# A change to a kernel

A Trainium2 kernel in Tile. Each change is traced through the code before it is run; then its result is given, and at the end why.

## The inputs

From the reference program:

~~~python
D_MODEL = 1024
BATCH = 1
SEQ = 128
DEPTH = 2
DEC_BATCH = 1
DEC_SEQ = 512
PAST_LEN = 128
GRID_W = 64
POS_BASE = 10000.0
EPS = 1e-6
N_MOD = 9
D_FF = 2816
N_HEADS_A = 16
HEAD_DIM_A = 64
D_INNER_A = N_HEADS_A * HEAD_DIM_A
N_GROUPS_A = 2
D_STATE = 128
CONV_A = 5
SSD_CHUNK = 128
D_XBC = D_INNER_A + 2 * N_GROUPS_A * D_STATE
POOL_WINDOWS = (2, 4, 8, 16)
N_POOL_GROUPS = len(POOL_WINDOWS)
POOL_GROUP_DIM = 128
D_POOL = N_POOL_GROUPS * POOL_GROUP_DIM
D_IN_EVEN = D_INNER_A + D_XBC + 2 * N_HEADS_A + D_POOL
D_OUT_EVEN = D_INNER_A + D_POOL
N_HEADS_C = 8
MLP_CHUNK = 128
D_C = 1024
HEAD_DIM_C = D_C // N_HEADS_C
D_D = 1024
CONV_D = 31
D_IN_ODD = 2 * D_C + 2 * D_D
D_OUT_ODD = D_C + D_D
N_EVEN = (DEPTH + 1) // 2
N_ODD = DEPTH // 2
kernel_name = 'hybrid_ssd_pool_gmlp_conformer_diffusion_step'
_first_inputs = setup_inputs
_narrow_inputs = setup_inputs
~~~

The reference program's inputs, by name, type and shape:

~~~text
x_prompt: float32 [1, 128, 1024]
x_sample: float32 [1, 512, 1024]
c: float32 [1, 1024]
state_ssd: float32 [1, 1, 2, 16, 64, 128]
c_ctx: float32 [1024]
w_mod: float32 [2, 1024, 9216]
b_mod: float32 [2, 9216]
norm_g: float32 [2, 3, 1024]
ffn_w_gate: float32 [2, 2, 1024, 2816]
ffn_w_up: float32 [2, 2, 1024, 2816]
ffn_w_down: float32 [2, 2, 2816, 1024]
ev_w_in: float32 [1, 1024, 3104]
ev_conv_w: float32 [1, 5, 1536]
ev_conv_b: float32 [1, 1536]
ev_dt_bias: float32 [1, 2, 16]
ev_a_log: float32 [1, 2, 16]
ev_d_skip: float32 [1, 16]
ev_ssd_norm_g: float32 [1, 1024]
ev_pool_w: float32 [1, 4, 128, 128]
ev_pool_scale: float32 [1, 512]
ev_w_out: float32 [1, 1536, 1024]
od_w_in: float32 [1, 1024, 4096]
od_v_ln_g: float32 [1, 1024]
od_v_ln_b: float32 [1, 1024]
od_sp_w: float32 [1, 8, 128, 128]
od_sp_b: float32 [1, 8, 128]
od_dw_w: float32 [1, 31, 1024]
od_dw_b: float32 [1, 1024]
od_cn_g: float32 [1, 1024]
od_cn_b: float32 [1, 1024]
od_w_out: float32 [1, 2048, 1024]
final_norm_g: float32 [1024]
~~~

## The kernel

This version passes the check below. Parts that the changes do not touch are left out, as marked.

~~~python
from contextlib import ExitStack
import numpy as np
import concourse.bass as bass
import concourse.bacc as bacc
import concourse.tile as tile
from concourse import mybir
from concourse.bass_utils import run_bass_kernel_spmd
F32 = mybir.dt.float32
F32R = mybir.dt.float32r
AF = mybir.ActivationFunctionType
ALU = mybir.AluOpType
PSUM = bass.MemoryType.PSUM
P = 128
D = 1024
KC = 8
T = 640
TH = 320
NP_TOK = 128
NCH = 5
DFF = 2816
NJ = 22
DEPTH = 2
# ... lines 23 to 31 stand in the diff
CONV_A = 5
CONV_D = 31
A, B = 0, 1
SL = (slice(0, TH), slice(TH, T))
SEGS = (((0, 128, 1), (128, 320, 0)), ((320, 640, 0),))
CV = {}
_o = 0
for _n, _w in (("b_mod", 2 * 72), ("norm_g", 2 * 3 * 8), ("final_g", 8), ("ev_cw", 5 * 12), ("ev_cb", 12),
               ("ssd_g", 8), ("pool_s", 4), ("dskip", 8), ("dw_w", 31 * 8), ("dw_b", 8), ("cn_g", 8),
               ("cn_b", 8), ("vln_g", 8), ("vln_b", 8)):
# ... lines 42 to 44 left out
def build(tc, ap):
    nc = tc.nc
    V, S, TE, G = nc.vector, nc.scalar, nc.tensor, nc.gpsimd
    ctx = ExitStack()
    with ctx:
        ctx.enter_context(tc.manual_schedule(engines={mybir.EngineType.PE}))
        cpool = ctx.enter_context(tc.tile_pool(name="consts", bufs=1))
        wpool = ctx.enter_context(tc.tile_pool(name="weights", bufs=1))
        spool = ctx.enter_context(tc.tile_pool(name="slabs", bufs=24))
        tpool = ctx.enter_context(tc.tile_pool(name="temps", bufs=8))
        pspool = ctx.enter_context(tc.tile_pool(name="psum", bufs=8, space=PSUM))
        state = {"pool": None, "ctx": None, "raw": None}
        uid = [0]
        def nm(p):
            uid[0] += 1
            return f"{p}_{uid[0]}"
# ... lines 61 to 73 stand in the diff
            return tpool.tile([P, cols], dt, tag="t", name=nm("tmp"))
        def psum(cols=512):
            return pspool.tile([P, cols], F32, tag="ps", name=nm("ps"))
        cv = cpool.tile([P, NCV], F32, name="cv")
        cst = cpool.tile([P, 3, P], F32, name="cst")
# ... lines 79 to 84 stand in the diff
        G.memset(ones_1, 1.0)
        G.memset(eps_t, EPS)
        def cvc(name, i):
            o = CV[name] + i
            return cv[:, o:o + 1]
        units = {}
        plan = []
        def add_unit(key, src, n, m):
            units[key] = (src, n, m)
            plan.append(key)
        for L in range(DEPTH):
            def ffn_units(f):
                for gi, (j0, j1) in enumerate(GROUPS):
# ... lines 98 to 111 left out
            else:
# ... lines 113 to 115 left out
                for q in range(2):
                    for kp in range(4):
                        add_unit(("ov", q, kp), ap["wov"][q, kp], 2, 512)
                for j in range(8):
                    add_unit(("ou", j), ap["woi"][j], 8, 128)
                for m in range(8):
                    add_unit(("ooc", m), ap["woo"][m, :, 0:8 * P], 8, 128)
                for m in range(8):
                    add_unit(("ood", m), ap["woo"][m, :, 8 * P:16 * P], 8, 128)
            ffn_units(1)
        loaded = {}
        wpos = [0]
# ... lines 128 to 141 stand in the diff
                wpos[0] += 1
        index = {k: i for i, k in enumerate(plan)}
        def W(key):
            prefetch(index[key] + LOOK)
            return loaded[key]
        mst = {}
        def open_mod():
            mst["ctx"] = ExitStack()
            mst["pool"] = mst["ctx"].enter_context(tc.tile_pool(name=nm("modw"), bufs=1, side="right",
                                                                reuse_waits="tile"))
            mst["crow"] = [mst["pool"].tile([P, D], F32, tag=f"crow{i}", name=nm("crow")) for i in range(2)]
            for i, t in enumerate(mst["crow"]):
                nc.scalar.dma_start(out=t, in_=ap["cc"][i].partition_broadcast(P))
                S.activation(out=t, in_=t, func=AF.Silu)
        def close_mod():
            mst["ctx"].close()
        def mod_items():
            for L in range(DEPTH):
                for idxs in ((0, 1), (2,), (3, 4), (5,), (6, 7), (8,)):
                    if L == 0 and idxs == (0, 1):
                        continue
                    for c in range(KC):
                        for idx in idxs:
                            yield L, idx, c
# ... lines 166 to 172 stand in the diff
                V.tensor_tensor_reduce(out=junk, in0=w, in1=mst["crow"][cond], scale=1.0,
                                       scalar=cvc("b_mod", L * 72 + idx * KC + c), op0=ALU.mult, op1=ALU.add,
                                       accum_out=mod[:, L, idx, c, cond:cond + 1])
            m = mod[:, L, idx, c, :]
            if idx in (1, 4, 7):
                V.tensor_scalar(out=m, in0=m, scalar1=1.0, scalar2=cvc("norm_g", (L * 3 + idx // 3) * 8 + c),
                                op0=ALU.add, op1=ALU.mult)
            elif idx in (2, 8):
                V.tensor_scalar(out=m, in0=m, scalar1=0.5, scalar2=None, op0=ALU.mult)
            done.add((L, idx, c))
        def pump(n):
            for _ in range(n):
                it = next(items, None)
# ... lines 186 to 194 left out
        acc = [None, None]
        def stats(H, src):
            sq = tmp()
            S.activation(out=sq, in_=src, func=AF.Square)
            if acc[H] is None:
                acc[H] = sq
            else:
                V.tensor_add(acc[H], acc[H], sq)
        def finish(H):
            ps = psum()
            TE.matmul(ps[:, :TH], lhsT=ones_d, rhs=acc[H], start=True, stop=True)
            rs = tmp()
            S.activation(out=rs, in_=ps[:, :TH], func=AF.Sqrt, bias=eps_t)
            V.reciprocal(rs, rs)
            acc[H] = None
            return rs
# ... lines 211 to 213 left out
        def apply_mod(H, c, rs, L, isc, ish, hnh, hnl):
            t = tmp()
            o = SL[H].start
            for (a, b, cond) in SEGS[H]:
                V.scalar_tensor_tensor(out=t[:, a - o:b - o], in0=x[c][:, a:b], scalar=mcol(L, isc, c, cond),
                                       in1=rs[:, a - o:b - o], op0=ALU.mult, op1=ALU.mult)
                S.activation(out=hnh[c][:, a:b], in_=t[:, a - o:b - o], func=AF.Identity,
                             bias=mcol(L, ish, c, cond))
                V.scalar_tensor_tensor(out=hnl[c][:, a:b], in0=t[:, a - o:b - o], scalar=mcol(L, ish, c, cond),
                                       in1=hnh[c][:, a:b], op0=ALU.add, op1=ALU.subtract)
        def mm3(ps, wh, wl, xh, xl, start, stop):
            TE.matmul(ps, lhsT=wh, rhs=xh, start=start, stop=False)
            TE.matmul(ps, lhsT=wh, rhs=xl, start=False, stop=False)
            TE.matmul(ps, lhsT=wl, rhs=xh, start=False, stop=stop)
        def run_units(H, keys, hnh, hnl, kouter=False, mid=None):
            pss = []
            ws = []
            for key in keys:
                ws.append(W(key))
                pss.append(psum())
# ... lines 234 to 240 stand in the diff
                        one(i, k)
                    if mid and k in mid:
                        mid[k]()
            else:
                for i in range(len(keys)):
                    for k in range(8):
                        one(i, k)
            return pss
        def x_update(H, m, ps, L, gidx):
            o = SL[H].start
            for (a, b, cond) in SEGS[H]:
                V.scalar_tensor_tensor(out=x[m][:, a:b], in0=ps[:, a - o:b - o], scalar=mcol(L, gidx, m, cond),
                                       in1=x[m][:, a:b], op0=ALU.mult, op1=ALU.add)
        def out_task(H, m, key, sh, sl, L, gidx, last):
            wh, wl = W(key)
# ... lines 256 to 262 stand in the diff
        def out_phase(keys, sh, sl, L, gidx, last, nxt=None, lag=3):
            if not last:
                for m in range(8):
                    for H in (A, B):
                        out_task(H, m, keys[m], sh, sl, L, gidx, False)
                return None
            seq = []
            for i in range(8 + lag):
                if i < 8:
                    seq.append((A, i))
                if i >= lag:
                    seq.append((B, i - lag))
# ... lines 275 to 300 stand in the diff
        def startup(keys):
            sctx = ExitStack()
            sp = sctx.enter_context(tc.tile_pool(name="startup", bufs=1, side="right"))
            ccol = sp.tile([P, 2 * KC], F32, name="ccol")
            nc.scalar.dma_start(out=ccol, in_=ap["ccol"])
# ... lines 306 to 333 left out
            def block(b):
# ... lines 335 to 343 left out
                for q in range(4):
                    TE.matmul(pt[:, 2 * q:2 * q + 2], lhsT=r[:, q * P:(q + 1) * P], rhs=msel, start=True, stop=True)
                for q in range(2):
                    c = 2 * b + q
                    V.tensor_scalar(out=mod[:, 0, 0, c, :], in0=pt[:, 2 * q:2 * q + 2], scalar1=cvc("b_mod", c),
                                    scalar2=None, op0=ALU.add)
                    m = mod[:, 0, 1, c, :]
                    V.tensor_scalar(out=m, in0=pt[:, 4 + 2 * q:6 + 2 * q], scalar1=cvc("b_mod", KC + c), scalar2=1.0,
                                    op0=ALU.add, op1=ALU.add)
                    V.tensor_scalar(out=m, in0=m, scalar1=cvc("norm_g", c), scalar2=None, op0=ALU.mult)
            rs = {}
            rs[A] = finish(A)
            rs[B] = finish(B)
            hnh = [slab(F32R) for _ in range(KC)]
            hnl = [slab(F32R) for _ in range(KC)]
            ws = [W(k) for k in keys]
            pss = {H: [psum() for _ in keys] for H in (A, B)}
            for b in range(4):
                block(b)
                for c in (2 * b, 2 * b + 1):
                    for H in (A, B):
                        apply_mod(H, c, rs[H], 0, 1, 0, hnh, hnl)
# ... lines 366 to 372 stand in the diff
        def ffn(L, f, prev):
            isc, ish, ig = (1, 0, 2) if f == 0 else (7, 6, 8)
            keys = [[("g", L, f, j), ("u", L, f, j)] for j in range(NJ)]
            hh, hl = {}, {}
            def post(H, j, pg, pu):
                if j not in hh:
                    hh[j] = slab(F32R, "p")
                    hl[j] = slab(F32R, "p")
                sg = tmp()
                S.activation(out=sg, in_=pg[:, :TH], func=AF.Silu)
                V.tensor_mul(sg, sg, pu[:, :TH])
# ... lines 384 to 390 stand in the diff
                for H in (A, B):
                    pu, = run_units(H, keys[1][1:], hnh, hnl)
# ... lines 393 to 399 stand in the diff
                post(A, 1, pa[2], pa[3])
                pb = run_units(B, keys[0] + keys[1], hnh, hnl, kouter=True)
                post(B, 0, pb[0], pb[1])
                post(B, 1, pb[2], pb[3])
            for gi, (j0, j1) in enumerate(GROUPS):
                for j in range(max(j0, 2), j1):
                    for H in (A, B):
                        pg, pu = run_units(H, keys[j], hnh, hnl)
                        post(H, j, pg, pu)
                    pump(3 if (L, f) == (0, 0) else 2)
                if gi < len(GROUPS) - 1:
# ... lines 411 to 413 left out
            def last(nxt):
                j0, j1 = GROUPS[-1]
                out_phase([("d", L, f, len(GROUPS) - 1, m) for m in range(8)], [hh[j] for j in range(j0, j1)],
                          [hl[j] for j in range(j0, j1)], L, ig, True, nxt)
            return last
        def c5(t):
            return t.rearrange("p (c t) -> p c t", t=P)
        def psum5():
            return ((psum(), 0, 3), (psum(), 3, 5))
        def ps5_at(ps, c, rows=slice(0, P)):
            t, c0, _ = ps[0] if c < 3 else ps[1]
            return t[rows, (c - c0) * P:(c - c0 + 1) * P]
        def even(prev):
            first = [("ei", "dt"), ("ei", 0), ("ei", 1), ("ei", 2)]
# ... lines 428 to 434 stand in the diff
            def pad_tile(n, zeros):
                t = ph.tile([P, n], F32, tag="s", name=nm("pad"))
                for a, b in zeros:
                    G.memset(t[:, a:b], 0.0)
                return t
            def fill(H, ps, pad, p0, s0):
                o = SL[H].start
                for (a, b, cond) in SEGS[H]:
                    d = a + p0 if cond == 1 else a - P + s0
                    S.copy(pad[:, d:d + b - a], ps[:, a - o:b - o])
# ... lines 445 to 448 left out
            def conv_post(H, u, ps):
# ... lines 450 to 454 left out
                pad = pads.pop(u)
                ci = u + 8 if u < 4 else u - 4
                ac = ph.tile([P, 642], F32, tag="s", name=nm("cacc"))
# ... lines 458 to 471 left out
            def pool_post(H, u, ps):
# ... lines 473 to 478 left out
                pad = pads.pop(u)
                cur = pad
                lo, hi = 0, 664
                sh = 1
                for step in range(g + 1):
                    nx = ph.tile([P, 664], F32, tag="s", name=nm("pl"))
                    if step == 0:
                        V.tensor_add(nx[:, 1:664], pad[:, 0:663], pad[:, 1:664])
                        lo, hi = 1, 664
                    else:
                        V.tensor_add(nx[:, lo + sh:hi - sh], cur[:, lo:hi - 2 * sh], cur[:, lo + 2 * sh:hi])
                        lo, hi = lo + sh, hi - sh
# ... lines 491 to 498 left out
            def pool_mm(g):
                yph[g] = slab(F32R)
                ypl[g] = slab(F32R)
                for H in (A, B):
                    ps = psum()
                    TE.matmul(ps[:, :TH], lhsT=poolw[:, g, :], rhs=pooled[g][:, SL[H]], start=True, stop=True)
                    t = tmp()
                    S.activation(out=t, in_=ps[:, :TH], func=AF.Copy, scale=cvc("pool_s", g))
                    split(t, yph[g][:, SL[H]], ypl[g][:, SL[H]])
# ... lines 508 to 522 left out
            wst = big("wst", [P, NCH, 32])
# ... lines 524 to 526 left out
            def dt_chain():
                ps = psum()
                pv = ps[:, :160].rearrange("p (c h) -> p c h", h=32)
# ... lines 530 to 534 left out
                bias = hrow[:, 0:1, :].to_broadcast([P, NCH, 32])
# ... lines 536 to 548 left out
            def cum_chain():
# ... lines 550 to 558 left out
                pv = pc[:, :160].rearrange("p (c h) -> p c h", h=32)
# ... lines 560 to 580 left out
            def b_chain(g):
                ps = psum5()
                for c in range(NCH):
                    TE.matmul(ps5_at(ps, c), lhsT=bc[g][:, c * P:(c + 1) * P], rhs=ident, start=True, stop=True)
                btok[g] = slab(F32, "p")
                for t, c0, c1 in ps:
                    S.copy(btok[g][:, c0 * P:c1 * P], t[:, :(c1 - c0) * P])
            def score_chain(g):
                ps = psum5()
                for c in range(NCH):
                    TE.matmul(ps5_at(ps, c), lhsT=bc[g][:, c * P:(c + 1) * P], rhs=bc[2 + g][:, c * P:(c + 1) * P],
                              start=True, stop=True)
                sle[g], sge[g] = slab(F32, "p"), slab(F32, "p")
                for t, c0, c1 in ps:
                    n = c1 - c0
                    for dst, tri in ((sle[g], tri_le), (sge[g], tri_ge)):
                        V.tensor_mul(c5(dst)[:, c0:c1, :], c5(t[:, :n * P]),
                                     tri[:, None, :].to_broadcast([P, n, P]))
            dt_post(A, pa[0])
            for i in range(3):
                conv_post(A, i, pa[1 + i])
            pb = run_units(B, first, hnh, hnl, kouter=True)
            dt_post(B, pb[0])
# ... lines 604 to 610 stand in the diff
                    conv_post(H, u, ps)
                if u in side:
                    side[u]()
            def z_task(H, j):
                def f():
                    ps, = run_units(H, [("ei", 12 + j)], hnh, hnl)
                    if H == A:
                        z[j] = slab(F32, "p")
                    S.activation(out=z[j][:, SL[H]], in_=ps[:, :TH], func=AF.Silu)
                return f
            def pool_task(H, g):
                def f():
                    ps, = run_units(H, [("ei", 20 + g)], hnh, hnl)
                    pool_post(H, 20 + g, ps)
                return f
            fillers = [z_task(H, j) for j in range(8) for H in (A, B)]
            fillers += [pool_task(H, g) for g in range(4) for H in (A, B)]
            def fill_one():
                if fillers:
                    fillers.pop(0)()
            xt, hf, hb, yps = {}, {}, {}, {}
            def tr_part(j):
                hf[j], hb[j] = slab(F32, "p"), slab(F32, "p")
                nc.sync.dma_start(out=hf[j][:, P:2 * P], in_=ap["st"][0, :, j * P:(j + 1) * P])
                nc.sync.dma_start(out=hb[j][:, 4 * P:5 * P], in_=ap["st"][1, :, j * P:(j + 1) * P])
                ps = psum5()
                for c in range(NCH):
                    TE.matmul(ps5_at(ps, c), lhsT=xs[j][:, c * P:(c + 1) * P], rhs=ident, start=True, stop=True)
                xt[j] = slab(F32, "p")
                for t, c0, c1 in ps:
                    S.copy(xt[j][:, c0 * P:c1 * P], t[:, :(c1 - c0) * P])
            def st_part(j):
                g = j // 4
                pst = []
                for d, cs in ((0, (0, 1, 2, 3)), (1, (0, 2, 3, 4))):
                    xw = slab(F32, "p")
                    w = wst[:, :, 16 * d + 2 * j:16 * d + 2 * j + 2]
                    V.tensor_mul(xw.rearrange("p (c h q) -> p c h q", c=NCH, h=2),
                                 xt[j].rearrange("p (c h q) -> p c h q", c=NCH, h=2),
                                 w[:, :, :, None].to_broadcast([P, NCH, 2, 64]))
                    p = psum()
                    for i, c in enumerate(cs):
                        TE.matmul(p[:, i * P:(i + 1) * P], lhsT=btok[g][:, c * P:(c + 1) * P],
                                  rhs=xw[:, c * P:(c + 1) * P], start=True, stop=True)
                    pst.append(p)
                fin = ph.tile([P, 2, P], F32, tag="fin", name=nm("fin"), bufs=1)
                for d in range(2):
                    S.copy(fin[:, d, :], pst[d][:, 0:P])
                nc.sync.dma_start(out=ap["ns"][:, :, j * P:(j + 1) * P].rearrange("d n q -> n d q"), in_=fin)
                for i in range(3):
                    for e in range(2):
# ... lines 662 to 664 left out
                        V.scalar_tensor_tensor(out=c5(hf[j])[:, c + 1, q], in0=c5(hf[j])[:, c, q],
# ... lines 666 to 672 left out
            def head_part(h):
# ... lines 674 to 693 left out
                for c in range(NCH):
                    S.activation(out=c5(Gm)[:, c, :], in_=c5(sge[g])[:, c, :], func=AF.Copy,
                                 scale=dt[:, c, 16 + h:17 + h])
# ... lines 697 to 701 left out
            def y_part(j):
                yp = psum5()
                for c in range(NCH):
                    for w in range(3 if c > 0 else 1):
                        for e in range(2):
                            q = slice(e * 64, e * 64 + 64)
                            Gm, ctf, ctb = heads[2 * j + e]
                            l, r = ((xt[j], Gm), (hf[j], ctf), (hb[j], ctb))[w]
                            TE.matmul(ps5_at(yp, c, q), lhsT=c5(l)[:, c, q], rhs=c5(r)[:, c, :],
                                      start=(w == 0), stop=(w == 2 or c == 0))
                for t, c0, c1 in yp:
                    sl = slice(c0 * P, c1 * P)
                    V.scalar_tensor_tensor(out=xs[j][:, sl], in0=xs[j][:, sl], scalar=cvc("dskip", j),
                                           in1=t[:, :(c1 - c0) * P], op0=ALU.mult, op1=ALU.add)
                    V.tensor_mul(z[j][:, sl], z[j][:, sl], xs[j][:, sl])
                for H in (A, B):
                    stats(H, z[j][:, SL[H]])
            tr_part(0)
            fill_one()
            st_part(0)
            head_part(0)
            fill_one()
            for j in range(8):
                head_part(2 * j + 1)
                fill_one()
                if j < 7:
                    tr_part(j + 1)
                if j == 3:
                    b_chain(1)
                fill_one()
                if j < 7:
                    st_part(j + 1)
                    if j == 3:
                        score_chain(1)
                    head_part(2 * j + 2)
                y_part(j)
            while len(fillers) > 2:
                fill_one()
            rs_y = [finish(A), finish(B)]
            for g in range(3):
                pool_mm(g)
            while fillers:
                fill_one()
            pool_mm(3)
            eop_tasks = [(H, m) for m in range(8) for H in (A, B)]
            for H, m in eop_tasks:
                out_task(H, m, eop[m], [yph[g] for g in range(4)], [ypl[g] for g in range(4)], 0, 5, False)
            yah, yal = [], []
            for j in range(8):
                yah.append(slab(F32R, "p"))
                yal.append(slab(F32R, "p"))
            for H in (A, B):
                for j in range(8):
                    t = tmp()
                    V.scalar_tensor_tensor(out=t, in0=z[j][:, SL[H]], scalar=cvc("ssd_g", j), in1=rs_y[H],
                                           op0=ALU.mult, op1=ALU.mult)
                    split(t, yah[j][:, SL[H]], yal[j][:, SL[H]])
            def last(nxt):
                out_phase([("eoa", m) for m in range(8)], yah, yal, 0, 5, True, nxt)
            return last
        def odd(prev):
            first = [("oga", 0), ("ogg", 0), ("oga", 1), ("ogg", 1)]
# ... lines 764 to 807 stand in the diff
                    for a, b in ((0, 15), (143, 158), (670, 685)):
                        G.memset(t[:, a:b], 0.0)
                    pads[j] = t
                sg = tmp()
                S.activation(out=sg, in_=pgg[:, :TH], func=AF.Sigmoid)
                o = SL[H].start
# ... lines 814 to 821 stand in the diff
            glu_post(B, 0, pb[0], pb[1])
            glu_post(B, 1, pb[2], pb[3])
# ... lines 824 to 831 stand in the diff
                          start=True, stop=True)
                for h in range(4 * hh, 4 * hh + 4):
                    V.scalar_tensor_tensor(out=spb[:, h, :], in0=ps[:, (h % 4) * P:(h % 4 + 1) * P],
                                           scalar=cvc("vln_b", h), in1=spb[:, h, :], op0=ALU.mult, op1=ALU.add)
            for q in range(2):
                pv = [psum() for _ in range(NCH)]
                for kp in range(4):
                    wh, wl = W(("ov", q, kp))
                    for kk in range(2):
# ... lines 841 to 856 stand in the diff
                V.tensor_scalar(out=vbig[:, c, :], in0=vbig[:, c, :], scalar1=vmv[:, c, 0:1], scalar2=vrs[:, c, :],
# ... lines 858 to 917 stand in the diff
        pv = ffn(0, 0, None)
        pv = even(pv)
        pv = ffn(0, 1, pv)
# ... lines 921 to 934 stand in the diff
    return np.ascontiguousarray(a.reshape(-1, P).T)
def constants():
    f = np.float32
    eye = np.eye(P, dtype=f)
# ... lines 939 to 942 left out
    quarter = D // 4
    freqs = np.exp((f(-np.log(10000.0)) * np.arange(quarter, dtype=f) / f(quarter)).astype(f)).astype(f)
    ar = np.arange(8, dtype=f)[:, None] * freqs
    ac = np.arange(GRID_W, dtype=f)[:, None] * freqs
# ... lines 947 to 951 left out
    for gi, win in enumerate(POOL_WINDOWS):
        for o, n in ((0, NP_TOK), (NP_TOK, T - NP_TOK)):
            t = np.arange(n)
            lo = np.clip(t - win // 2, 0, n)
            hi = np.clip(t - win // 2 + win, 0, n)
# ... lines 957 to 961 left out
    return dict(cst=cst, sel=sel, msel=msel, posr=posr, posc=posc, pinv=pinv)
def layout(i):
# ... lines 964 to 966 left out
    xt = np.concatenate([i["x_prompt"][0], i["x_sample"][0]], axis=0).T
# ... lines 968 to 1014 left out
~~~

## The check

Each version is built for the chip and then run in the instruction-level simulator with its race detector on. The run must end, and the outputs must be finite and agree with the reference within bounds. A version can fail by a data race, a semaphore race, a deadlock, NaN or inf, wrong values, a read of memory that it has not written, or a refusal by the build. The simulator fills memory that was never written with NaN and refuses most reads of bytes that still belong to an earlier tile. Tile gives a tile its slot at its first write; tiles of one tag take their slots in the order in which the code first writes them, while other ready work may be reordered; a deadlock over slots is found when the kernel is built. The race detector takes semaphore waits and drains, with what follows from them, as order. Queue order serves between TensorE's matmuls and transposes, except in the row-tile case below; on another engine it does not order a compute instruction's write after an earlier compute instruction's read, whatever the distance. It also counts as data races, when nothing orders them, two engines on one PSUM bank and 32-partition quadrant, reads included; two matmuls from different row tiles of one tiling mode into one bank and quadrant; and two Pool instructions in which different Q7 cores both read or both write the same 16 partitions, the cores being counted from each operand's start partition. A wait on an engine's compute instruction covers its earlier compute instructions. Most reads of SBUF or PSUM bytes last written under another tensor's name are refused, padding included.

## Change 1, to the kernel above

~~~diff
--- before.py
+++ after.py
@@ -23,9 +23,14 @@
 NMOD = 9
 NH = 16
 EPS = 1e-6
-WB = 11
+WB = 10
+S_UNITS = 5
+DB = 7
 RB = 3
 PE_TAPS = 4
+CONV_LATE = 3000
+SV_LAG = 3
+LN_AT = 11
 GRID_W = 64
 GROUPS = ((0, 8), (8, 15), (15, 22))
 POOL_WINDOWS = (2, 4, 8, 16)
@@ -61,13 +66,17 @@
         def slab(dt=F32, where="s", cols=T):
             pool = spool if where == "s" else state["pool"]
             return pool.tile([P, cols], dt, tag="s", name=nm("slab"))
-        def open_phase(bufs, raw=False):
+        yclose = []
+        def open_phase(bufs, rb):
             state["ctx"] = ExitStack()
             state["pool"] = state["ctx"].enter_context(tc.tile_pool(name=nm("phase"), bufs=bufs, reuse_waits="tile"))
-            state["raw"] = state["pool"] if raw else None
+            state["raw"] = state["pool"]
+            state["rb"] = rb
         def close_phase():
             if state["ctx"] is not None:
                 state["ctx"].close()
+                while yclose:
+                    yclose.pop().close()
                 state["ctx"] = None
                 state["raw"] = None
         def tmp(cols=TH, dt=F32):
@@ -79,6 +88,7 @@
         ident, tri_le, tri_ge = cst[:, 0, :], cst[:, 1, :], cst[:, 2, :]
         ones_d = cpool.tile([P, P], F32, name="ones_d")
         ones_1 = cpool.tile([P, P], F32, name="ones_1")
+        dummy = cpool.tile([P, 1], F32, name="dummy")
         eps_t = cpool.tile([P, 1], F32, name="eps_t")
         mod = cpool.tile([P, DEPTH, NMOD, KC, 2], F32, name="mod")
         G.memset(ones_d, 1.0 / D)
@@ -128,14 +138,28 @@
         LOOK = 2
         def load_unit(key):
             src, n, m = units[key]
-            rp, rtag, rb = (wpool, "w", WB) if state["raw"] is None else (state["raw"], "raw", RB)
+            rp, rtag, rb = (wpool, "w", WB) if state["raw"] is None else (state["raw"], "raw", state["rb"])
             raw = rp.tile([P, n, m], F32, tag=rtag, name=nm("wr"), bufs=rb)
             nc.sync.dma_start(out=raw, in_=src.rearrange("p (n m) -> p n m", m=m))
-            hi = wpool.tile([P, n, m], F32R, tag="w", name=nm("wh"), bufs=WB)
-            lo = wpool.tile([P, n, m], F32R, tag="w", name=nm("wl"), bufs=WB)
-            S.copy(hi, raw)
-            V.tensor_sub(lo, raw, hi)
-            loaded[key] = (hi, lo)
+            kind = key[0]
+            if kind == "d" and not (key[3] == len(GROUPS) - 1 and key[4] < S_UNITS):
+                pool, kw, step = state["pool"], dict(tag="wd", bufs=DB), n
+            elif kind in ("d", "eoa", "ood"):
+                pool, kw, step = (spool if key[-1] < S_UNITS else state["pool"]), dict(tag="s"), 4
+            elif kind in ("eop", "ooc"):
+                pool, kw, step = state["pool"], dict(tag="s"), 4
+            else:
+                pool, kw, step = wpool, dict(tag="w", bufs=WB), n
+            his, los = [], []
+            for k0 in range(0, n, step):
+                k1 = min(n, k0 + step)
+                hi = pool.tile([P, k1 - k0, m], F32R, name=nm("wh"), **kw)
+                lo = pool.tile([P, k1 - k0, m], F32R, name=nm("wl"), **kw)
+                S.copy(hi, raw[:, k0:k1, :])
+                V.tensor_sub(lo, raw[:, k0:k1, :], hi)
+                his += [hi[:, i, :] for i in range(k1 - k0)]
+                los += [lo[:, i, :] for i in range(k1 - k0)]
+            loaded[key] = (his, los)
         def prefetch(i):
             while wpos[0] < len(plan) and wpos[0] <= i:
                 load_unit(plan[wpos[0]])
@@ -166,7 +190,7 @@
         items = mod_items()
         done = set()
         def mod_item(L, idx, c):
-            w = mst["pool"].tile([P, D], F32, tag="wm", name=nm("wm"), bufs=2)
+            w = state["raw"].tile([P, D], F32, tag="raw", name=nm("wm"), bufs=state["rb"])
             nc.sync.dma_start(out=w, in_=ap["wm"][L, idx * KC + c])
             for cond in range(2):
                 junk = mst["pool"].tile([P, D], mybir.dt.bfloat16, tag="junk", name=nm("junk"), bufs=1)
@@ -234,7 +258,7 @@
             def one(i, k):
                 wh, wl = ws[i]
                 m = units[keys[i]][2]
-                mm3(pss[i][:m, :TH], wh[:, k, :], wl[:, k, :], hnh[k][:, SL[H]], hnl[k][:, SL[H]], k == 0, k == 7)
+                mm3(pss[i][:m, :TH], wh[k], wl[k], hnh[k][:, SL[H]], hnl[k][:, SL[H]], k == 0, k == 7)
             if kouter:
                 for k in range(8):
                     for i in range(len(keys)):
@@ -256,7 +280,7 @@
             n = len(sh)
             ps = psum()
             for k in range(n):
-                mm3(ps[:, :TH], wh[:, k, :], wl[:, k, :], sh[k][:, SL[H]], sl[k][:, SL[H]], k == 0, k == n - 1)
+                mm3(ps[:, :TH], wh[k], wl[k], sh[k][:, SL[H]], sl[k][:, SL[H]], k == 0, k == n - 1)
             x_update(H, m, ps, L, gidx)
             if last:
                 stats(H, x[m][:, SL[H]])
@@ -275,26 +299,30 @@
             ra = None
             for (H, m) in seq:
                 out_task(H, m, keys[m], sh, sl, L, gidx, True)
+                if H == A and m == 5:
+                    S.activation(out=dummy, in_=acc[A][:, 0:1], func=AF.Sqrt)
                 if H == B and m == 8 - lag:
                     ra = finish(A)
+                    if nxt:
+                        nxt(A, ra, range(0, 2))
             if nxt:
-                nxt(A, ra)
+                nxt(A, ra, range(2, KC))
         def boundary(first_keys, L, isc, ish, prev):
             need_mod(L, isc)
             need_mod(L, ish)
             hnh = [None] * KC
             hnl = [None] * KC
-            def nxt(H, rs):
-                if H == A:
+            def nxt(H, rs, cs):
+                if cs[0] == 0 and H == A:
                     prefetch(index[first_keys[-1]])
                     for c in range(KC):
                         hnh[c] = slab(F32R)
                         hnl[c] = slab(F32R)
-                for c in range(KC):
+                for c in cs:
                     apply_mod(H, c, rs, L, isc, ish, hnh, hnl)
             prev(nxt)
             def mid():
-                nxt(B, finish(B))
+                nxt(B, finish(B), range(KC))
             pa = run_units(A, first_keys, hnh, hnl, kouter=True, mid={1: mid})
             close_phase()
             return hnh, hnl, pa
@@ -366,7 +394,7 @@
                 for c in (2 * b, 2 * b + 1):
                     for H in (A, B):
                         for (wh, wl), ps in zip(ws, pss[H]):
-                            mm3(ps[:, :TH], wh[:, c, :], wl[:, c, :], hnh[c][:, SL[H]], hnl[c][:, SL[H]],
+                            mm3(ps[:, :TH], wh[c], wl[c], hnh[c][:, SL[H]], hnl[c][:, SL[H]],
                                 c == 0, c == 7)
             sctx.close()
             return hnh, hnl, pss
@@ -384,7 +412,7 @@
                 split(sg, hh[j][:, SL[H]], hl[j][:, SL[H]])
             if prev is None:
                 hnh, hnl, pss = startup(keys[0] + keys[1][:1])
-                open_phase(16, raw=True)
+                open_phase(16, RB)
                 open_mod()
                 for H in (A, B):
                     post(H, 0, pss[H][0], pss[H][1])
@@ -393,7 +421,7 @@
                     post(H, 1, pss[H][2], pu)
             else:
                 hnh, hnl, pa = boundary(keys[0] + keys[1], L, isc, ish, prev)
-                open_phase(16, raw=True)
+                open_phase(16, RB)
                 if (L, f) == (0, 1):
                     open_mod()
                 post(A, 0, pa[0], pa[1])
@@ -428,7 +456,7 @@
             hnh, hnl, pa = boundary(first, 0, 4, 3, prev)
             need_mod(0, 8)
             close_mod()
-            open_phase(29)
+            open_phase(28, 2)
             ph = state["pool"]
             def big(name, shape, dt=F32):
                 return ph.tile(shape, dt, tag=name, name=nm(name), bufs=1)
@@ -604,7 +632,7 @@
             for i in range(3):
                 conv_post(B, i, pb[1 + i])
             eop = [("eop", m) for m in range(8)]
-            side = {3: dt_chain, 5: cum_chain, 7: lambda: b_chain(0), 9: lambda: score_chain(0)}
+            side = {3: dt_chain, 7: cum_chain, 8: lambda: b_chain(0), 10: lambda: score_chain(0)}
             for u in range(3, 12):
                 for H in (A, B):
                     ps, = run_units(H, [("ei", u)], hnh, hnl)
@@ -764,44 +792,42 @@
             hnh, hnl, pa = boundary(first, 1, 4, 3, prev)
             pump(1000)
             close_mod()
-            open_phase(20)
+            open_phase(18, 3)
             ph = state["pool"]
-            def big(name, shape, dt=F32):
-                return ph.tile(shape, dt, tag=name, name=nm(name), bufs=1)
-            vbig = big("vbig", [P, NCH, D])
-            spw = big("spw", [P, 8, P])
-            spb = big("spb", [P, 8, P])
-            vst = big("vst", [P, NCH, 2, 6])
-            vmv = big("vmv", [P, NCH, 2])
+            vctx = ExitStack()
+            vp = vctx.enter_context(tc.tile_pool(name="vpool", bufs=1, side="right", reuse_waits="tile"))
+            vbig = vp.tile([P, NCH, D], F32, name="vbig")
+            spw = vp.tile([P, 8, P], F32, name="spw")
+            spb = vp.tile([P, 8, P], F32, name="spb")
+            vst = vp.tile([P, NCH, 2, 6], F32, name="vst")
+            vmv = vp.tile([P, NCH, 2], F32, name="vmv")
+            vrs = vp.tile([P, NCH, 1], F32, name="vrs")
             nc.scalar.dma_start(out=spw, in_=ap["spw"].rearrange("p (h t) -> p h t", t=P))
             nc.scalar.dma_start(out=spb, in_=ap["spb"][0].rearrange("(h t) -> h t", t=P).partition_broadcast(P))
             pads = {}
             co = {}
-            bg = []
-            def conv_steps(j):
+            def conv(j):
                 pad = pads.pop(j)
+                dg = ph.tile([P, PE_TAPS, P], F32, tag="s", name=nm("diag"))
+                for i in range(PE_TAPS):
+                    S.activation(out=dg[:, i, :], in_=ident, func=AF.Copy, scale=cvc("dw_w", i * 8 + j))
                 ac = ph.tile([P, 655], F32, tag="s", name=nm("cacc"))
-                V.tensor_scalar(out=ac, in0=pad[:, 0:655], scalar1=cvc("dw_w", j), scalar2=cvc("dw_b", j),
-                                op0=ALU.mult, op1=ALU.add)
-                yield
-                for i in range(1, CONV_D - 1):
-                    V.scalar_tensor_tensor(out=ac, in0=pad[:, i:i + 655], scalar=cvc("dw_w", i * 8 + j), in1=ac,
-                                           op0=ALU.mult, op1=ALU.add)
-                    yield
-                co[j] = slab(F32, "p")
-                i = CONV_D - 1
-                for a, b, d in ((0, 128, 0), (128, 640, 15)):
-                    V.scalar_tensor_tensor(out=co[j][:, a:b], in0=pad[:, a + d + i:b + d + i],
-                                           scalar=cvc("dw_w", i * 8 + j), in1=ac[:, a + d:b + d],
-                                           op0=ALU.mult, op1=ALU.add)
-                yield
-            def bgrun(n):
-                while n > 0 and bg:
-                    try:
-                        next(bg[0])
-                        n -= 1
-                    except StopIteration:
-                        bg.pop(0)
+                for q0, q1 in ((0, 328), (328, 655)):
+                    ps = psum()
+                    for i in range(PE_TAPS):
+                        TE.matmul(ps[:, :q1 - q0], lhsT=dg[:, i, :], rhs=pad[:, i + q0:i + q1],
+                                  start=(i == 0), stop=(i == PE_TAPS - 1))
+                    S.activation(out=ac[:, q0:q1], in_=ps[:, :q1 - q0], func=AF.Identity, bias=cvc("dw_b", j))
+                with tc.high_priority(offset=-CONV_LATE):
+                    for i in range(PE_TAPS, CONV_D - 1):
+                        V.scalar_tensor_tensor(out=ac, in0=pad[:, i:i + 655], scalar=cvc("dw_w", i * 8 + j), in1=ac,
+                                               op0=ALU.mult, op1=ALU.add)
+                    co[j] = slab(F32, "p")
+                    i = CONV_D - 1
+                    for a, b, d in ((0, 128, 0), (128, 640, 15)):
+                        V.scalar_tensor_tensor(out=co[j][:, a:b], in0=pad[:, a + d + i:b + d + i],
+                                               scalar=cvc("dw_w", i * 8 + j), in1=ac[:, a + d:b + d],
+                                               op0=ALU.mult, op1=ALU.add)
             def glu_post(H, j, pga, pgg):
                 if H == A:
                     t = ph.tile([P, 685], F32, tag="s", name=nm("pad"))
@@ -814,8 +840,6 @@
                 for (a, b, cond) in SEGS[H]:
                     d = a + 15 if cond == 1 else a + 30
                     V.tensor_mul(pads[j][:, d:d + b - a], sg[:, a - o:b - o], pga[:, a - o:b - o])
-                if H == B:
-                    bg.append(conv_steps(j))
             glu_post(A, 0, pa[0], pa[1])
             glu_post(A, 1, pa[2], pa[3])
             pb = run_units(B, first, hnh, hnl, kouter=True)
@@ -824,8 +848,9 @@
             for j in range(2, 8):
                 for H in (A, B):
                     pga, pgg = run_units(H, [("oga", j), ("ogg", j)], hnh, hnl)
+                    if H == A:
+                        conv(j - 2)
                     glu_post(H, j, pga, pgg)
-                    bgrun(7)
             for hh in range(2):
                 ps = psum()
                 TE.matmul(ps[:, :512], lhsT=ones_1, rhs=spw[:, 4 * hh:4 * hh + 4, :].rearrange("p h t -> p (h t)"),
@@ -841,16 +866,16 @@
                         k = 2 * kp + kk
                         for c in range(NCH):
                             tk = slice(c * P, (c + 1) * P)
-                            TE.matmul(pv[c], lhsT=hnh[k][:, tk], rhs=wh[:, kk, :], start=(k == 0), stop=False)
-                            TE.matmul(pv[c], lhsT=hnh[k][:, tk], rhs=wl[:, kk, :], start=False, stop=False)
-                            TE.matmul(pv[c], lhsT=hnl[k][:, tk], rhs=wh[:, kk, :], start=False, stop=(k == 7))
-                    bgrun(7)
+                            TE.matmul(pv[c], lhsT=hnh[k][:, tk], rhs=wh[kk], start=(k == 0), stop=False)
+                            TE.matmul(pv[c], lhsT=hnh[k][:, tk], rhs=wl[kk], start=False, stop=False)
+                            TE.matmul(pv[c], lhsT=hnl[k][:, tk], rhs=wh[kk], start=False, stop=(k == 7))
+                    if q == 0 and kp in (0, 2):
+                        conv(6 + kp // 2)
                 for c in range(NCH):
                     S.activation(out=vbig[:, c, q * 512:(q + 1) * 512], in_=pv[c], func=AF.Gelu_apprx_tanh)
                     V.bn_stats(vst[:, c, q, :], vbig[:, c, q * 512:(q + 1) * 512])
             for c in range(NCH):
                 V.bn_aggr(vmv[:, c, :], vst[:, c, :, :])
-            vrs = big("vrs", [P, NCH, 1])
             S.activation(out=vrs, in_=vmv[:, :, 1:2], func=AF.Sqrt, bias=eps_t)
             V.reciprocal(vrs, vrs)
             for c in range(NCH):
@@ -858,60 +883,68 @@
                                 op0=ALU.subtract, op1=ALU.mult)
             yc = {}
             ych, ycl = [], []
-            prev_u = None
-            def sv(j, us):
+            def sv(j):
                 ps = psum5()
                 for c in range(NCH):
                     TE.matmul(ps5_at(ps, c), lhsT=vbig[:, c, j * P:(j + 1) * P], rhs=spw[:, j, :], start=True, stop=True)
-                yc[j] = slab(F32, "p")
+                u = yc[j]
                 for t, c0, c1 in ps:
                     n = c1 - c0
-                    V.scalar_tensor_tensor(out=c5(yc[j])[:, c0:c1, :], in0=c5(t[:, :n * P]), scalar=cvc("vln_g", j),
+                    w = tmp(n * P) if n * P <= TH else slab(F32, "p")[:, :n * P]
+                    V.scalar_tensor_tensor(out=c5(w), in0=c5(t[:, :n * P]), scalar=cvc("vln_g", j),
                                            in1=spb[:, j:j + 1, :].to_broadcast([P, n, P]), op0=ALU.mult, op1=ALU.add)
-                for H in (A, B):
-                    V.tensor_mul(yc[j][:, SL[H]], yc[j][:, SL[H]], us[H])
+                    V.tensor_mul(u[:, c0 * P:c1 * P], u[:, c0 * P:c1 * P], w)
             for j in range(8):
-                us = []
                 for H in (A, B):
                     pu, = run_units(H, [("ou", j)], hnh, hnl)
-                    u = tmp()
-                    S.activation(out=u, in_=pu[:, :TH], func=AF.Gelu_apprx_tanh)
-                    us.append(u)
-                    bgrun(4)
-                if prev_u is not None:
-                    sv(*prev_u)
-                prev_u = (j, us)
-            sv(*prev_u)
+                    if H == A:
+                        yc[j] = slab(F32, "p")
+                    S.activation(out=yc[j][:, SL[H]], in_=pu[:, :TH], func=AF.Gelu_apprx_tanh)
+                if j >= SV_LAG:
+                    sv(j - SV_LAG)
+            for j in range(8 - SV_LAG, 8):
+                sv(j)
             for j in range(8):
                 ych.append(slab(F32R))
                 ycl.append(slab(F32R))
                 split(yc[j], ych[j], ycl[j])
-            for m in range(8):
-                for H in (A, B):
-                    out_task(H, m, ("ooc", m), ych, ycl, 1, 5, False)
-                    bgrun(5)
-            bgrun(1000)
+            vctx.close()
+            yctx = ExitStack()
+            yp = yctx.enter_context(tc.tile_pool(name="ypool", bufs=10, side="right", reuse_waits="tile"))
             ydh, ydl = [], []
             for j in range(8):
-                ydh.append(slab(F32R))
-                ydl.append(slab(F32R))
-            for H in (A, B):
-                s1 = tmp()
-                V.tensor_add(s1, co[0][:, SL[H]], co[1][:, SL[H]])
-                for j in range(2, 8):
-                    V.tensor_add(s1, s1, co[j][:, SL[H]])
-                ps = psum()
-                TE.matmul(ps[:, :TH], lhsT=ones_d, rhs=s1, start=True, stop=True)
+                ydh.append(yp.tile([P, T], F32R, tag="s", name=nm("ydh")))
+                ydl.append(slab(F32R, "p") if j >= 2 else yp.tile([P, T], F32R, tag="s", name=nm("ydl")))
+            pm, pq = {}, {}
+            def ln_sum(H, js):
+                if js[0] == 0:
+                    pm[H] = psum()
+                for j in js:
+                    TE.matmul(pm[H][:, :TH], lhsT=ones_d, rhs=co[j][:, SL[H]], start=(j == 0), stop=(j == 7))
+            def ln_sq(H):
+                pq[H] = psum()
                 for j in range(8):
-                    V.tensor_sub(co[j][:, SL[H]], co[j][:, SL[H]], ps[:, :TH])
-                    stats(H, co[j][:, SL[H]])
-                rs = finish(H)
+                    V.tensor_sub(co[j][:, SL[H]], co[j][:, SL[H]], pm[H][:, :TH])
+                    sq = tmp()
+                    S.activation(out=sq, in_=co[j][:, SL[H]], func=AF.Square)
+                    TE.matmul(pq[H][:, :TH], lhsT=ones_d, rhs=sq, start=(j == 0), stop=(j == 7))
+            def ln_out(H):
+                rs = tmp()
+                S.activation(out=rs, in_=pq[H][:, :TH], func=AF.Sqrt, bias=eps_t)
+                V.reciprocal(rs, rs)
                 for j in range(8):
                     t = tmp()
                     V.scalar_tensor_tensor(out=t, in0=co[j][:, SL[H]], scalar=cvc("cn_g", j), in1=rs,
                                            op0=ALU.mult, op1=ALU.mult)
                     S.activation(out=t, in_=t, func=AF.Silu, bias=cvc("cn_b", j))
                     split(t, ydh[j][:, SL[H]], ydl[j][:, SL[H]])
+            steps = {LN_AT: lambda: (ln_sum(A, range(8)), ln_sum(B, range(8))),
+                     LN_AT + 2: lambda: (ln_sq(A), ln_out(A)), LN_AT + 4: lambda: (ln_sq(B), ln_out(B))}
+            for i in range(16):
+                if i in steps:
+                    steps[i]()
+                out_task((A, B)[i % 2], i // 2, ("ooc", i // 2), ych, ycl, 1, 5, False)
+            yclose.append(yctx)
             def last(nxt):
                 out_phase([("ood", m) for m in range(8)], ydh, ydl, 1, 5, True, nxt)
             return last
@@ -921,14 +954,14 @@
         pv = ffn(1, 0, pv)
         pv = odd(pv)
         pv = ffn(1, 1, pv)
-        def final(H, rs):
-            for c in range(KC):
+        def final(H, rs, cs):
+            for c in cs:
                 t = tmp()
                 V.scalar_tensor_tensor(out=t, in0=x[c][:, SL[H]], scalar=cvc("final_g", c), in1=rs,
                                        op0=ALU.mult, op1=ALU.mult)
                 nc.sync.dma_start(out=ap["yT"][:, c, SL[H]], in_=t)
         pv(final)
-        final(B, finish(B))
+        final(B, finish(B), range(KC))
         close_phase()
 def chunk_cols(a):
     a = np.asarray(a)
~~~

### Trace

1. Hunks in order.
- Constants: WB 11→10, S_UNITS 5, DB 7, SV_LAG 3, LN_AT 11.
- `open_phase(bufs, rb)`: each phase now has a raw ring. `yclose` is popped in `close_phase`.
- `dummy` is a new [P,1] constant.
- `load_unit`: hi/lo tiles go to tag "wd" (phase), "s" of spool, "s" of the phase, or "w", cut by `step`.
- `mod_item`: reads through the "raw" ring of `state["raw"]`.
- `mm3` operands become list entries.
- `out_phase`/`nxt`: split into channel ranges, plus an early Sqrt into `dummy`.
- ffn: `open_phase(16, RB)`. even: `open_phase(28, 2)`, side tasks moved. odd: `open_phase(18, 3)`, `vpool`, PE taps, `sv` lagged by 3, `ypool`, interleaved LN.
- `final`: takes channels.

2. `mod_item` calls `state["raw"].tile(...)`, and `close_phase` sets `state["raw"] = None`. Does `need_mod(0, 8)` or `pump(1000)` after a boundary still find an item? Items for L=0 number 8+16+8+16+8 = 56. ffn(0,0) pumps 3 for each j in 2..21, so 60, and (0,8) is done. In total 128 items exist and the three ffn calls pump 60+40+40 = 140. Nothing remains, so None is never dereferenced.

3. ffn space in bytes. Consts: 2336+1536+512+512+32+32+1152 = 6112. "w" 10·4096 = 40960, spool 24·2560 = 61440, temps 8·1280 = 10240: 118752 so far. Phase: 16·2560 + 3·4096 + 7·4096 = 81920. Mod pool: two crow and junk, 10240. Sum 210912. The Trainium skill gives about 208 KiB usable, so about 1,900 remain from what is printed. If x lay outside spool, the earlier version would already need 194496+20480 = 214976, so the printed numbers place x inside the 24 slabs.

4. odd space: 118752 + 18·2752 (49536) + 12288 + vpool 20480+4096+4096+256+64+32 = 29024. Sum 209600, which is about 3,200 under. `ypool` at 25600 opens after `vctx.close()` and is smaller than vpool.

5. Spool during the last group of "d". n = 7 gives pieces of 4 and 3, so 4 slabs per unit for m<5. Beside x, 16 slabs are free, which hold units 0..3. Does unit 4 block? Its slots need B0, and `seq` gives A3, B0, A4; B0 does not read unit 4. Units 5..7 use "wd", where 7 slots hold three hi/lo pairs. At (B,5) `nxt` wants 16 slabs, and B4 has already finished with unit 4. No cycle.

6. Even's ring falls from 29 to 28. The eoa units 5..7 take 12 slabs beside the 16 of yah/yal, 28 exactly, once z is consumed. The middle of the loop depends on `head_part` and `conv_post`, whose allocations are left out, so nothing is claimed there.

7. conv on TensorE: `dg` is fully written by four activations, `pad` is memset at its gaps and filled by `glu_post`. Widths 328 and 327 fit one bank. ACT writes `ac` before V reads it. `conv(j - 2)` runs when pads j-2 has both halves; the last two run at q=0, kp 0 and 2. These close.

8. odd's phase ring, tag "s", 18 slots. Who uses it after the convs? `co[j] = slab(F32, "p")` eight times, all needed by `ln_sum`, which comes later. `yc[j]`, eight, needed until `split(yc[j], ...)`. `w` in `sv`: the first PSUM half has n·P = 384 > 320, so it takes `slab(F32, "p")`; the 256-wide half uses tmp. The "ooc" units: `elif kind in ("eop", "ooc")` with n=8 and step 4 give hi, lo, hi, lo, 4 slots per unit.

9. When are the ooc units loaded? `W(key)` prefetches index+2, and the plan places ooc directly after ou. `W(("ou",6))` loads ooc0 and `W(("ou",7))` loads ooc1. First writes by code order are then: yc0..yc5 with the w's of sv(0), sv(1), sv(2); ooc0 (4); yc6; w of sv(3); ooc1 (4); yc7; w of sv(4); w of sv(5), sv(6), sv(7).

10. Run by hand. First trips, j = 0..2: co 8 + yc up to 3 = 11, with no w. At j=5: 8+6 = 14 and a w makes 15. At j=6, ooc0 raises 14 to 18, full, and yc6 is the nineteenth.

11. Can yc6 still get a slot? `split(yc[0])` needs spool slabs for `ych`, released when the ou matmuls have read hnh/hnl. PE may run ahead: ou6 A,B, sv(3), ou7 A,B, sv(4) take 2+2+2+2 = 8 banks, so ou7 B is reached. The splits of yc0, yc1 and yc2 then become possible and free 3 slots. yc6 enters, w of sv(3) enters, sv(3) ends and yc3 is split. So the nineteenth tile alone does not hang the kernel.

12. Next is ooc1. Live: co 8, yc4, yc5, yc6, ooc0 4 = 15. Three of ooc1's four tiles fit, making 18. The fourth waits. What could release a slot?
- yc4 needs `split(yc[4])`, after sv(4), whose w comes after ooc1 and yc7 in the same tag.
- yc5 and yc6 need sv(5) and sv(6), likewise behind it.
- ooc0 is read by `out_task` for m=0, after sv(7) in PE's fixed order.
- co is read by `ln_sum` at step 11 of that loop, later still.
Every holder waits on a tile queued behind the blocked one. Even counting at w of sv(4) directly: 8 + yc4..yc7 4 + ooc0 4 + ooc1 4 = 20 live before w, against 18. Reordering of V or ACT work cannot change this, since same-tag first writes keep code order.

13. Remaining places, briefly. `ydl` for j≥2 takes 6 phase slabs after yc is gone. `dummy` is written and never read. ln_sq subtracts from co before squaring, and pm holds one bank per half. `yctx` closes after the phase that reads it. These add no earlier fault.

14. Weighing: spaces fit on printed lines, the mod ring is never None in use, and even's middle remains unseen. The odd phase's slot cycle among ooc1, the w of sv(4) and yc4 holds on every schedule, and the build's slot allocation would meet it before any simulation. Forecast: deadlock over slots of tag "s" in the odd phase, found at build.

Verdict before the run: it deadlocks (chance of passing: 8 in 100).

### Result

The version deadlocked.

~~~text
DeadlockException: Deadlock detected!
Tile slab_928_6312 (needed by I-6313, InstTensorTensor from kernel.py::676) is waiting for a slot of tag 's' of pool 'phase_769' (bufs=28); all of that tag's slots are held by slab_790_5309, slab_792_5319, slab_800_5391, slab_814_5492, slab_822_5564, slab_830_5636, slab_838_5708, slab_853_5814, slab_856_5824, slab_864_5896, slab_872_5968, slab_875_5978, slab_876_5979, slab_884_6053, slab_885_6056, slab_886_6057, slab_889_6067, slab_894_6101, slab_905_6147, slab_906_6148, slab_907_6161, slab_914_6213, slab_915_6214, slab_916_6227, slab_921_6270, slab_922_6272, slab_923_6273, slab_926_6283.
Tile wr_1140_7586 (needed by I-7587, InstDMACopy from kernel.py::143) is waiting for a slot of tag 'raw' of pool 'phase_769' (bufs=2); all of that tag's slots are held by wr_1068_7144, wr_1104_7365.
Tile wh_1069_7146 (needed by I-7148, InstTensorCopy from kernel.py::158) is waiting for a slot of tag 'w' of pool 'weights' (bufs=10); all of that tag's slots are held by wh_1026_6902, wh_891_6072, wh_918_6241, wh_954_6460, wh_990_6681, wl_1027_6903, wl_892_6073, wl_919_6242, wl_955_6461, wl_991_6682.
If the tiles on a line above must be live at the same time, raise bufs= for their tag or give some of them another tag.
  line 1041, in kernel: with tile.TileContext(nc) as tc:
~~~

## Trying a fix

Line 676 is `V.tensor_mul(xw...` in `st_part`. Counting `nm()` calls makes `slab_928` the first `xw` of `st_part(1)`. The 28 holders: `bc[1]` to `bc[3]`, `xs[0..7]`, `btok[0]`, `sle[0]`, `sge[0]` (14); `hf`, `hb`, `xt` for j=0 and 1 (6); `z[0]`, `z[1]`; likely three slabs for each of heads 0 and 1 (6). `y_part(0)` releases head tiles and `xt[0]`, but its matmuls follow `st_part(1)` on TensorE. `open_phase(28, 2)` took away the 29th slot. `y_part(j)` must therefore precede `st_part(j + 1)`; another slot costs 2656 bytes beside tiles whose sizes are left out. The `raw` and `w` lines only follow. The same slip stands in the odd phase (steps 9 to 12): `ooc` units overfill 18 slots, so they return to `wpool`.

~~~diff
--- before.py
+++ after.py
@@ -147,5 +147,5 @@
             elif kind in ("d", "eoa", "ood"):
                 pool, kw, step = (spool if key[-1] < S_UNITS else state["pool"]), dict(tag="s"), 4
-            elif kind in ("eop", "ooc"):
+            elif kind == "eop":
                 pool, kw, step = state["pool"], dict(tag="s"), 4
             else:
@@ -758,4 +758,5 @@
                     b_chain(1)
                 fill_one()
+                y_part(j)
                 if j < 7:
                     st_part(j + 1)
@@ -763,5 +764,4 @@
                         score_chain(1)
                     head_part(2 * j + 2)
-                y_part(j)
             while len(fillers) > 2:
                 fill_one()
~~~

Before `y_part(j)` the even ring peaks at 28, all already written, and `y_part(0)` then frees ten slots ahead of `xw`. In odd, eight `co`, eight `yc` and one `w` make 17 of 18. Three `ooc` units take 6 of the 10 `w` slots; later `ydl` and `ood` 5 to 7 take exactly 18. No pool grows. The risk lies in left-out lines of `head_part` and `pool_post`, and in later phases that the build has not yet reached. Chance of passing: 69 in 100.

The patched version passed the check.

The run confirms both edits together, not on a chip. The `y_part` move cures the even fault; the `ooc` edit was never tested alone. "must therefore precede" is too strong: `open_phase(29, 2)` would restore the missing slot, if space allows. The head slabs were a guess at left-out lines. Given up are `st_part(j + 1)`, `head_part(2 * j + 2)` and, at `j == 3`, `score_chain(1)` ahead of `y_part(j)` on TensorE, and the phase-ring slots for `ooc`.

## Why change 1 failed

The rule comes from the check's statement of Tile's slots: a first write waits for a free slot of its tag, and deadlocks if every holder's release lies behind that write. TensorE's fixed order put `y_part(j)` behind `st_part(j + 1)`. Before the change, the ring of 29 had exactly one slot over the 28 live tiles, and the two `xw` tiles could use it in turn.

On a chip. The build stops while the instructions are being ordered, so no program exists and nothing reaches a chip.

The trace in hindsight. The outcome was right by a cause other than the reported one: steps 8 to 12 traced the odd phase, while the message stops in `even`. Step 14 is false in taking the odd phase's deadlock for what the build would report. Step 6 saw 29 become 28 but checked only the end, and set the middle aside as left out, though `st_part` before `y_part` is printed. Its 12+16 = 28 recounts correctly.

The odd count also holds on paper: 8 `co`, 4 `yc` and 8 pieces for ooc0 and ooc1 make 20, and `w` makes 21 against 18. No run reached it unmended: the failing version stopped earlier, and the patched version had already moved `ooc` out of that ring. Step 3's place for `x` is an inference.

To carry over. When a change lowers a tag's `bufs` by even one, or puts more tiles under the tag, count the tiles live at the tightest point of every loop trip. That point is often where the next trip's tiles are first written before the consumer that frees the current ones.
